# A change to a kernel

A Trainium2 kernel in raw Bass. Each change is traced through the code before it is run; then its result is given, and at the end why.

## The inputs

From the reference program:

~~~python
D_MODEL = 1024
BATCH = 1
SEQ = 128
DEPTH = 2
DEC_BATCH = 1
DEC_SEQ = 512
PAST_LEN = 128
GRID_W = 64
N_DIR = 2
N_ADA = 6
RMS_EPS = 1e-6
N_A_LAYERS = (DEPTH + 1) // 2
N_B_LAYERS = DEPTH // 2
A_HEADS = 8
A_DK = D_MODEL // 16
A_DV = D_MODEL // A_HEADS
A_CHUNK = 64
A_QK = A_HEADS * A_DK
A_V = A_HEADS * A_DV
A_COLS = 2 * A_QK + 2 * A_V + 2 * N_DIR * A_HEADS
B_HEAD_DIM = 64
B_HEADS = D_MODEL // B_HEAD_DIM
B_LORA_W = 64
B_LORA_A = 64
B_LORA_G = 128
B_DECAY_SCALE = 0.606531
B_LN_EPS = 64e-5
D_FF = 128 * ((8 * D_MODEL // 3 + 127) // 128)
N_EXPERTS = 8
TOP_K = 2
D_FF_EXPERT = D_FF // 2
kernel_name = 'bidir_mlstm_rwkv7_prefix_diffusion_step'
~~~

The reference program's inputs, by name, type and shape:

~~~text
x_prompt: float32 [1, 128, 1024]
x_sample: float32 [1, 512, 1024]
state_mlstm_C: float32 [1, 1, 2, 8, 64, 128]
state_mlstm_n: float32 [1, 1, 2, 8, 64]
state_mlstm_m: float32 [1, 1, 2, 8]
state_rwkv_S: float32 [1, 1, 2, 16, 64, 64]
c: float32 [1, 1024]
c_ctx: float32 [1024]
w_ada: float32 [2, 1024, 6144]
b_ada: float32 [2, 6144]
g_norm1: float32 [2, 1024]
g_norm2: float32 [2, 1024]
w_m_in: float32 [1, 1024, 3104]
b_m_in: float32 [1, 3104]
g_m_head: float32 [1, 1024]
w_m_out: float32 [1, 1024, 1024]
mu_rwkv: float32 [1, 6, 1024]
w_rkv: float32 [1, 3, 1024, 1024]
w_decay0: float32 [1, 2, 1024]
w_decay1: float32 [1, 2, 1024, 64]
w_decay2: float32 [1, 2, 64, 1024]
w_iclr0: float32 [1, 2, 1024]
w_iclr1: float32 [1, 2, 1024, 64]
w_iclr2: float32 [1, 2, 64, 1024]
w_gate1: float32 [1, 1024, 128]
w_gate2: float32 [1, 128, 1024]
k_k: float32 [1, 1024]
k_a: float32 [1, 1024]
r_k: float32 [1, 16, 64]
g_ln_x: float32 [1, 1024]
b_ln_x: float32 [1, 1024]
w_rwkv_out: float32 [1, 1024, 1024]
w_ff_gu: float32 [1, 1024, 5632]
w_ff_down: float32 [1, 2816, 1024]
w_router: float32 [1, 1024, 8]
b_router: float32 [1, 8]
w_exp_gu: float32 [1, 8, 1024, 2816]
w_exp_down: float32 [1, 8, 1408, 1024]
g_final: float32 [1024]
~~~

## The kernel

This version passes the check below. Parts that the changes do not touch are left out, as marked.

~~~python
from contextlib import ExitStack
import numpy as np
import concourse.bass as bass
from concourse import mybir
F32 = mybir.dt.float32
ALU = mybir.AluOpType
ACT = mybir.ActivationFunctionType
AX = mybir.AxisListType
P = 128
D = 1024
KT = D // P
LAT, CTX = 512, 128
# ... lines 13 to 16 left out
AH, DK, DV = 8, 64, 128
CH = TOK // P
BH, HD = 16, 64
# ... lines 20 to 58 left out
    def done(self, ins, name):
        assert self.names[self.next] == name, (self.names[self.next], name)
        self.next = (self.next + 1) % len(self.names)
        ins.then_inc(self.sem, 1)
    def wait(self, eng, name, lap=0):
        eng.wait_ge(self.sem, lap * len(self.names) + self.at[name])
# ... lines 65 to 83 left out
    for n, (c, kind) in enumerate(VK):
# ... lines 85 to 95 left out
        pe += ([f"D{u + 1}"] if u + 1 < NU else []) + [f"num{u}"] + ([f"S{u + 1}"] if u + 1 < NU else []) + [f"C{u}"]
        dve += [f"P{u}"] + ([f"mask{u + 1}"] if u + 1 < NU else [])
        if u:
            dve += unit_tail(u - 1)
        if hf and n - 1 in SECOND:
            dve += [f"ms{n - 1}"]
        if hf and n + 2 < len(MGRP):
            pool += [f"ng{n + 2}"]
        if u and (u - 1) // 2 in SECOND:
            pool += [f"add{u - 1}"]
        if hf and n + 2 < len(MGRP):
            pool += [f"kw{n + 2}"]
        if hf == 0 and n - 2 in SECOND:
            pool += [f"hn{n - 2}"]
    dve += unit_tail(NU - 1)
    pool += [f"add{NU - 1}"]
    dve += ["ms9", "hn9"]
    act += ["sq9", "ln9", "rs9"]
    for n in SECOND:
        pe += [f"hT{n}"]
        dve += [f"mo{n}"]
    return pe, act, dve, pool
def unit_tail(u):
    return [f"floor{u}", f"den{u}", f"rden{u}", f"h{u}", f"C{u}"]
def row_norm_act(u):
    n, hf = u // 2, u % 2
    if hf:
        return [f"sq{n - 1}"] if n - 1 in SECOND else []
    return [f"ln{n - 2}", f"rs{n - 2}"] if n - 2 in SECOND else []
LEVELS = (4, 8, 16, 32, 64)
# ... lines 126 to 133 stand in the diff
GRAM = {"pe": [f"{k}{i}" for k, i in PIECES], "act": [f"{k}{i}" for k, i in PIECES if k in BYACT],
        "dve": [f"{k}{i}" for k, i in PIECES if k not in BYACT]}
MASKS = [f"off2{i}" for i in range(3)] + ["off4", "off8", "Ark", "off16", "off32", "off64"]
INV = {"pe": [f"Y2{i}" for i in range(3)] + [f"{ph}{lv}{i}" for lv in LEVELS for ph in ("YTX" if lv < 64 else "YTZ") for i in range(3)],
       "act": [f"{ph}{lv}{i}" for lv in LEVELS for ph in ("TX" if lv < 64 else "TZ") for i in range(3)],
       "dve": [f"Y{lv}{i}" for lv in (2,) + LEVELS for i in range(3)]}
POST = {"pe": [f"WU{i}" for i in range(3)] + [f"PR{i}" for i in range(3)] + ["end"], "act": [f"WU{i}" for i in range(3)],
        "dve": [n for i in range(3) for n in (f"PT{i}", f"RW{i}")]}
RUN = {"f": [(t, t + 1) for t in range(7)], "b": [(17 - t, 16 - t) for t in range(7)], "cf": [(8, 9), (9, None)], "cb": [(19, 18), (18, None)]}
ROWS = [("f", "b", 0), ("cf", "cb", 0), ("f", "b", 1), ("f", "b", 2), ("cf", "cb", 1)] + [("f", "b", t) for t in range(3, 7)]
CHAIN = {"pe": ["in0"] + [n for k, (fa, bd, t) in enumerate(ROWS) for n in ([f"{fa}{t}", f"{bd}{t}"] if k != 1 else []) + (["cf0", "cb0"] if k == 0 else []) + ([f"in{k + 1}"] if 0 < k < 8 else [])] + ["y"], "act": [f"{fa}{t}" for fa, bd, t in ROWS],
         "dve": [f"{bd}{t}" for fa, bd, t in ROWS]}
LAST = {"pe": ["yc", "var"], "act": ["sq", "ln", "std"], "dve": ["y", "yn", "yg"]}
HT = TOK // 2
SEVEN = ("P1", "P2", "P3", "P5", "P4", "P6", "P7")
SUMS = ["S1", "S3", "S4a", "S4", "S2"]
TOKENS = ["T1", "T2", "T4", "T3"]
KEEP = ["C11", "U2", "U4", "C12", "U3", "C21", "C22"]
KEPT_BY = {"P2": "C11", "P3": "C12", "P5": "C22", "P4": "C21", "P6": "U2", "P7": "U3"}
ADD = ["c1lo", "C11", "P3", "P5a", "P5b", "P4", "U2", "m1", "base2", "m2"]
ADDED_BY = {"P2": "C11", "P3": "P3", "P5": "P5b", "P4": "P4", "P6": "U2", "P7": "m2"}
IN_EXTRA = (3, 4, 9, 10, 11, 12)
FF_LAST = 7 * FT
PRODUCTS = ("P1", "P2", "P4", "P6", "P7", "P5", "P3")
FFD_SUMS = ["S1", "S2", "S3", "S4"]
FFD_PARTS = ((0, 4), (4, 8), (8, 11))
FFD_T = [f"T{n}{g}" for g in range(len(FFD_PARTS)) for n in (1, 2, 4, 3)]
FFD = {"act": ["c1"], "dve": ["base1", "C11", "U2", "U3", "base2", "C21", "U4", "C22", "base3", "C12"]}
def build(nc, A):
    with ExitStack() as ctx:
# ... lines 164 to 180 left out
        PS = ctx.enter_context(nc.psum_tensor("PS", [P, 8, 512], F32))
# ... lines 182 to 287 left out
        XX = r(UNITS // 2, 2, 2, HD)
        BY = r(UNITS, HD)
        QM = r(UNITS, 2, HD)
        St = r(UNITS, HD)
# ... lines 292 to 300 left out
        So = tr[:, 12 * TOK + 3 * P:12 * TOK + 4 * P].rearrange("p (d n) -> p d n", d=2)
        pend = tr[:, 12 * TOK + 4 * P:12 * TOK + 4 * P + 2 * UNITS].rearrange("p (a u) -> p a u", a=2)
# ... lines 303 to 308 left out
        WU = XX.rearrange("p m a r n -> p (m a) r n")
        PT = BY
# ... lines 311 to 315 left out
        unit_at = slot_of = lambda v, h: v ^ h
        side = lambda u: heads[u % 2]
        values = lambda u, h: Vt[side(u), u % C64 // 2, h]
        keys = lambda u, h, w: KBt[side(u), u // 2, w, h]
        def Barb(u, h):
            at, far = kbt_at + (u // 2 * 4 + 2 + h) * HD, la_at + slot_of(u, h) * P + HD
            return arena[side(u), at:at + 2 * (far - at)].rearrange("p (a n) -> p a n", a=2)[:, :, 0:HD]
        piece_bank = lambda n: 6 * (n % 2)
# ... lines 324 to 330 left out
        def of_pair(a, i):
            if i == 2:
                return a.rearrange("p (d c) n -> p d c n", d=2)[:, :, 8:10].rearrange("p k r n -> p r k n")
            return a[:, 10 * i:10 * i + 8].rearrange("p (k r) n -> p r k n", r=2)
        def bank_pair(b, i, w):
            n = len(PAIRS[i][0])
            return PS[:, b:b + 2, 0:n * w].rearrange("p r (k m) -> p r k m", k=n)
# ... lines 338 to 391 left out
        BY_VECTOR = (tuple(range(KT)), (1, 3, 5, 7), (), (1, 3, 5, 7))
# ... lines 393 to 416 left out
        gram_pe, gram_act, gram_dve = (Steps(sem(f"gram_{e}"), GRAM[e]) for e in ("pe", "act", "dve"))
        masks = Steps(sem("masks"), MASKS)
        inv_pe, inv_act, inv_dve = (Steps(sem(f"inv_{e}"), INV[e]) for e in ("pe", "act", "dve"))
        post_pe, post_act, post_dve = (Steps(sem(f"post_{e}"), POST[e]) for e in ("pe", "act", "dve"))
        chain_pe, chain_act, chain_dve = (Steps(sem(f"chain_{e}"), CHAIN[e]) for e in ("pe", "act", "dve"))
# ... lines 422 to 452 left out
        base, after = {}, []
# ... lines 454 to 473 left out
        def seven_bank(k, name, first=0):
            b = (first + 7 * k + SEVEN.index(name)) % 6
# ... lines 476 to 489 left out
        def stream(sp, dram, first, count, width):
            n0 = slab_n["sp"]
            def load(k, slot):
                src = dram[k + first] if isinstance(k, int) else dram[bass.ds(k + first, 1)].rearrange("a p n -> p (a n)")
# ... lines 494 to 523 left out
        def mm_tile(pe, a, w, src, kt_n, last_wait=None, each=None):
# ... lines 525 to 548 left out
        def _(sp):
# ... lines 550 to 625 left out
            def st_load(j):
                if j:
                    chain_pe.wait(sp, "y", j - 1)
                for n, u in enumerate((0, 17)):
                    sp.dma_start(St[:, u], A["S0"][j, :, n]).then_inc(st_in, 16)
            rkv_load(0)
            rkv_load(1)
            for j in range(KT):
# ... lines 634 to 639 left out
                chain_act.wait(sp, "cf1", j)
                chain_dve.wait(sp, "cb1", j)
                sp.dma_start(A["S_out"][j], So).then_inc(st_out, 16)
# ... lines 643 to 668 left out
        def _(pool):
# ... lines 670 to 737 left out
            for j in range(KT):
# ... lines 739 to 743 left out
                for i in range(3):
                    gram_dve.wait(pool, f"GB{i}", j)
                    masks.done(pool.tensor_tensor(of_pair(LTm[:, 0], i), of_pair(LA[:, :, 0], i), off2.to_broadcast([P, 2, len(PAIRS[i][0]), HD]), ALU.mult), f"off2{i}")
# ... lines 747 to 772 left out
        def _(pe):
# ... lines 774 to 820 left out
            def norm_tile(n, first):
                return (lambda kt: normed_wait(pe, n, kt)) if first else None
# ... lines 823 to 851 left out
            def normed(n, name, first):
                at = {"P1": 0, "P2": 4}.get(name)
                if not first or at is None:
# ... lines 855 to 1014 left out
            for p in range(4):
                w1, w2, first = ffd_slab(2 * p), ffd_slab(2 * p + 1), p == 0
                slab_wait(pe, FFD0 + 2 * p)
                if first:
# ... lines 1019 to 1021 left out
                if first:
# ... lines 1023 to 1027 left out
                ffd_pe.done(product(ffd_bank(p, "P4"), w2[:, 1], T4d, half_k, (lambda i: fdt.wait(pe, f"T4{part_of(i)}")) if first else None), "P4")
# ... lines 1029 to 1031 left out
                if first:
# ... lines 1033 to 1065 left out
            eye_of = lambda hs: cst("eye64", hs)
# ... lines 1067 to 1082 left out
            def key_norm(j):
                prep_act.wait(pe, "sqk", j)
                if j:
                    prep_act.wait(pe, "a_hi", j)
                prep_pe.done(two(6, cst("headones"), T1), "knorm")
            def gate_mm(j):
                if j:
                    prep_dve.wait(pe, "kmax", j)
                else:
                    prep_act.wait(pe, "a_lo", 0)
                prep_pe.done(product_of(prep_out(j, "gate"), l2_of(j)[:, 2], lhid[:, 2]), "gate")
            def bonus(j):
                prep_act.wait(pe, "gate", j)
                prep_dve.wait(pe, "rkk", j)
                if j:
                    post_dve.wait(pe, "RW2", j - 1)
                else:
                    gram_act.wait(pe, "KB2", 0)
                prep_pe.done(two(6, rk_heads, T5), "bonus")
            def piece(j, n):
                kind, i = PIECES[n]
                b = piece_bank(n)
                if n >= 2:
                    k0, i0 = PIECES[n - 2]
                    (gram_act if k0 in BYACT else gram_dve).wait(pe, f"{k0}{i0}", j)
# ... lines 1108 to 1113 left out
                elif j:
                    post_dve.wait(pe, "RW1", j - 1)
                if kind == "V":
# ... lines 1117 to 1119 left out
                if kind == "KB":
# ... lines 1121 to 1124 left out
                if kind in ("GK", "GB"):
                    prep_dve.wait(pe, "B1" if i else "B0", j)
                    for k in range(len(PAIRS[i][0])):
                        for r in range(2):
                            u = PAIRS[i][r][k]
                            for h, hs in enumerate(heads):
                                m = pe.matmul(PS[token(u, h), b + r, k * P:(k + 1) * P], KBf[hs, unit_at(u, h) // 2, 0 if kind == "GK" else 1, unit_at(u, h) % 2],
                                              QR[hs, unit_at(u, h), 0:2 + j % 2:1 + j % 2], start=True, stop=True)
                if kind == "Q":
                    for k in range(len(PAIRS[i][0])):
                        for r in range(2):
                            u = PAIRS[i][r][k]
                            for h, hs in enumerate(heads):
                                m = pe.matmul(PS[heads[r], b + h, k * HD:(k + 1) * HD], QR[hs, unit_at(u, h), 0], eye_of(hs), start=True, stop=True)
                if kind == "MV":
                    gram_dve.wait(pe, f"GK{i}", j)
                    gram_act.wait(pe, "V0", j)
                    for k in range(len(PAIRS[i][0])):
                        for r in range(2):
                            u = PAIRS[i][r][k]
                            for h, hs in enumerate(heads):
                                m = pe.matmul(PS[heads[r], b + h, k * HD:(k + 1) * HD], MA[token(u, h), u, 0], values(unit_at(u, h), h), start=True, stop=True)
# ... lines 1147 to 1167 left out
                            m = pe.matmul(PS[heads[r], 2 * i + h, k * HD:(k + 1) * HD], LTm[token(v, h), OFF[lv] % 3, v], inverse(v)[token(v, h)], start=True, stop=True)
                inv_pe.done(m, f"Y{lv}{i}")
            def turn_inverse(j, lv, i):
                inv_dve.wait(pe, f"Y{lv}{i}", j)
                for k, v in enumerate(PAIRS[i][0]):
                    m = pe.transpose(PS[:, 2 * i, k * P:(k + 1) * P], XX[:, v // 2, 0].rearrange("p r n -> p (r n)"), cst("ident"))
                inv_pe.done(m, f"T{lv}{i}")
            def double(j, lv, i):
                inv_act.wait(pe, f"T{lv}{i}", j)
                for k in range(len(PAIRS[i][0])):
                    if lv < 64:
                        for r in range(2):
                            v = PAIRS[i][r][k]
                            for h in range(2):
                                m = pe.matmul(PS[token(v, h), 2 * i + r, k * HD:(k + 1) * HD], turned_inverse(v, h), BY[heads[r], beside(v, h)], start=True, stop=True)
                    else:
                        for h in range(2):
                            for r in range(2):
                                v = PAIRS[i][r][k]
                                m = pe.matmul(PS[heads[r], 2 * i + (r ^ h), k * HD:(k + 1) * HD], BY[heads[r], beside(v, h)], turned_inverse(v, h), start=True, stop=True)
                inv_pe.done(m, f"X{lv}{i}" if lv < 64 else f"Z{lv}{i}")
            def solve(j, i):
                inv_act.wait(pe, f"Z64{i}", j)
                for k in range(len(PAIRS[i][0])):
                    for r in range(2):
                        v = PAIRS[i][r][k]
                        for h in range(2):
                            m = pe.matmul(PS[token(v, h), 2 * i + r, k * P:(k + 1) * P], turned_inverse(v, h), QM[heads[r], beside(v, h)].rearrange("p a n -> p (a n)"), start=True, stop=True)
                post_pe.done(m, f"WU{i}")
            def transition(j, i):
# ... lines 1198 to 1206 stand in the diff
                        for h, hs in enumerate(heads):
                            m = pe.matmul(PS[hs, b + r, k * P:(k + 1) * P], WU[side(u), slot_of(u, h), 0], Barb(u, h), start=True, stop=True)
                post_pe.done(m, f"PR{i}")
            def y_at(hs, u):
                c = u % C64
                return PS[hs, 4 + c % 2, (c // 2) * HD:(c // 2 + 1) * HD]
            def y_inputs(j):
                masks.wait(pe, "Ark", j)
                for c in range(C64):
                    for h, hs in enumerate(heads):
                        pe.matmul(y_at(hs, c), values(c, h), MA[side(c), slot_of(c, h), 1], start=c < 2, stop=False)
                for u in range(UNITS):
# ... lines 1219 to 1235 stand in the diff
                    chain_pe.done(m, f"in{n}")
            def chain_step(j, n):
                fa, bd, t = ROWS[n]
                chain_pe.wait(pe, f"in{n}", j)
                for q, run in enumerate((fa, bd)):
                    u = RUN[run][t][0]
# ... lines 1242 to 1248 stand in the diff
                    m = pe.matmul(y_at(hs, u), St[hs, u], QR[hs, u, 1 + par], start=False, stop=u in (10, 7))
                return m
            for which in ("w_lo", "w_hi", "a_lo", "a_hi"):
                lora_mm(0, which)
            key_norm(0)
            gate_mm(0)
            for n in range(len(PIECES)):
                piece(0, n)
                if n == 9:
                    bonus(0)
            for j in range(KT):
                nxt = j + 1 < KT
                par = j % 2
                gram_dve.wait(pe, "GB2", j)
                gram_act.wait(pe, "MV2", j)
                for i in range(3):
                    first_inverse(j, i)
                if nxt:
                    lora_mm(j + 1, "w_lo")
                for lv in LEVELS:
                    for i in range(3):
                        correction(j, lv, i)
                    if nxt and lv < 16:
# ... lines 1272 to 1285 stand in the diff
                    transition(j, i)
                y_inputs(j)
                if nxt:
                    bonus(j + 1)
                pe.wait_ge(st_in, 32 * j + 32)
                post_dve.wait(pe, "RW2", j)
                post_pe.wait(pe, "end", j)
                state_inputs(j, 0)
                for n, (fa, bd, t) in enumerate(ROWS):
                    if fa == "f" or t:
                        chain_step(j, n)
                    if fa == "f":
                        y_state(t)
                        y_state(17 - t)
                        if nxt and t < 6:
                            piece(j + 1, t)
                    if n + 1 < len(ROWS):
                        state_inputs(j, n + 1)
                y_state(18)
                y_state(9)
                chain_act.wait(pe, "f6", j)
                chain_dve.wait(pe, "b6", j)
                y_state(7)
                chain_pe.done(y_state(10), "y")
                for n in range(6, len(PIECES) + 1):
                    if n == 8:
                        last_dve.wait(pe, "y", j)
                        last_pe.done(two(4, cst("center"), y_in(j)), "yc")
                    if n == 10:
                        last_act.wait(pe, "sq", j)
                        last_pe.done(two(2, cst("headmean"), T3), "var")
                    if nxt and n < len(PIECES):
# ... lines 1318 to 1427 left out
            with pe.Else():
                def gate_up(e, first):
                    for k in range(ET):
# ... lines 1431 to 1434 left out
                        if k == 0 and not first:
                            pe.wait_ge(turned_dve, e)
                            pe.wait_ge(turned_act, e * 2)
                        for t in range(2):
                            for kt in range(KT):
                                if first and k == 0 and t == 0 and kt % 2 == 0:
# ... lines 1441 to 1512 left out
        def _(act):
# ... lines 1514 to 1519 left out
            def norm_root(n):
                act.wait_ge(norm_sum, n + 1)
                act.activation(rstd[:], stats, ACT.Ln, bias=cst("eps"), scale=1.0 / D).then_inc(norm_ln, 1)
                act.wait_ge(norm_ln, n + 1)
                act.activation(rstd[:], rstd[:], ACT.Exp, scale=-0.5).then_inc(norm_std, 1)
# ... lines 1525 to 1529 left out
            def copy_rows(group, bank):
# ... lines 1531 to 1533 left out
                act.activation(ada_rows[:, group % 2], PS[:, bank, 0:256], ACT.Copy).then_inc(ada_copied, 1)
            copy_rows(0, 0)
            copy_rows(1, 1)
            def copy_late(group):
                act.wait_ge(ada_used, group + 1)
                act.activation(late_rows[group], late_bank[group], ACT.Copy).then_inc(ada_copied, 1)
            def norm_b(n, buf, layer, which):
                for kt in range(KT):
                    act.wait_ge(norm_x, 8 * n + kt + 1)
                    for s, (lo, hi) in enumerate(HALVES[0:1] if kt in BY_VECTOR[n] else HALVES):
                        act.activation(buf[:, kt, lo:hi], buf[:, kt, lo:hi], ACT.Identity,
                                       bias=mods[:, layer, 3 * which, kt, s:s + 1],
                                       scale=gs[:, layer, which, kt, s:s + 1]).then_inc(norm_done, 2 if kt in BY_VECTOR[n] else 1)
# ... lines 1547 to 1549 left out
            def log_gates():
# ... lines 1551 to 1554 left out
                mact.done(act.activation(tmp_row[R], tmp_row[R], ACT.Exp, scale=-1.0), "expf")
                mact.wait(act, "expf")
                mact.done(act.activation(tmp_row[R], tmp_row[R], ACT.Ln, bias=1.0), "lnf")
            def row_weights():
                mdve.wait(act, "m11")
                mdve.wait(act, "gl")
                mact.done(act.activation(gi[R], gf[R], ACT.Exp, scale=-1.0), "em")
# ... lines 1562 to 1570 left out
            def finish_in(k):
                for n in (2 * k, 2 * k + 1):
                    in_dve.wait(act, "C22" if n % 2 else "C12", k)
                    if n < 18:
                        act.activation(z[:, n], z[:, n], ACT.Copy, scale=DK ** -0.5).then_inc(in_fin, 1)
# ... lines 1576 to 1592 left out
            for n, (c, kind) in enumerate(VK):
                if kind != "k":
                    mpe.wait(act, f"T{n}")
                    dst = vaug[:, c, 4 * int(kind[1]):4 * int(kind[1]) + 4, 0:DV]
                    mact.done(act.activation(dst, PS[:, n % 4, :].rearrange("p (h n) -> p h n", h=4), ACT.Copy), f"T{n}")
# ... lines 1598 to 1604 left out
            def root_rows(n):
                c = MGRP[n][1]
                mdve.wait(act, f"ms{n}")
                mact.done(act.activation(ms[:, c], ms[:, c], ACT.Ln, bias=cst("eps"), scale=1.0 / DV), f"ln{n}")
                mact.wait(act, f"ln{n}")
                mact.done(act.activation(ms[:, c], ms[:, c], ACT.Exp, scale=-0.5), f"rs{n}")
# ... lines 1611 to 1622 left out
            def residual_laps(n, buf, pe_steps, act_steps, dve_steps, u, tiles):
                for k in range(4):
# ... lines 1625 to 1627 left out
                    act_steps.done(act.activation(u[0], seven_bank(k, "P1"), ACT.Copy), "c1")
# ... lines 1629 to 1640 left out
            for k in range(FT):
# ... lines 1642 to 1644 left out
                ffg_act.done(act.activation(ff_u[0], seven_bank(k, "P1"), ACT.Copy), "c1")
# ... lines 1646 to 1649 left out
            for p in range(4):
# ... lines 1651 to 1653 left out
                ffd_act.done(act.activation(c1d, ffd_bank(p, "P1"), ACT.Copy), "c1")
# ... lines 1655 to 1660 left out
            for n in (1, 2, 5, 3):
                on, an = neg[n]
                act.activation(on, an, ACT.Copy, scale=-1.0).then_inc(xx_act, 1)
# ... lines 1664 to 1669 left out
            for k in range(12):
# ... lines 1671 to 1673 left out
                rk_act.done(act.activation(rkv_u[0], seven_bank(k, "P1"), ACT.Copy), "c1")
# ... lines 1675 to 1678 left out
            for t, fn in enumerate((ACT.Tanh, ACT.Copy, ACT.Sigmoid)):
# ... lines 1680 to 1689 left out
            def key_square(j):
# ... lines 1691 to 1693 left out
                prep_act.done(act.activation(T1, rkv[j % 2][:, 1], ACT.Square, scale=vcol("k_k", j)), "sqk")
            def key_rsqrt(j):
                act.preload_act_table_set("natural_log_exp_and_others")
                prep_dve.wait(act, "kmax", j)
                prep_act.done(act.activation(T1, T1, ACT.Ln, scale=2.0 ** 32), "knln")
                prep_act.wait(act, "knln", j)
                prep_act.done(act.activation(T1, T1, ACT.Exp, bias=cst("kk_back"), scale=-0.5), "knorm")
            def decays(j, d):
                prep_dve.wait(act, f"c{d}", j)
                prep_act.done(act.activation(T5, T6, ACT.Exp, scale=-DECAY), f"e1{d}")
            def growths(j, d):
                prep_act.done(act.activation(T6, T6, ACT.Exp, scale=DECAY), f"e2{d}")
            def chunk_ends(j, d):
                prep_act.wait(act, f"e1{d}", j)
                k = 0 if d else 63
                prep_act.done(act.activation(pend[:, j % 2, d * C64:(d + 1) * C64].unsqueeze(2),
                                             T5.rearrange("p (c n) -> p c n", c=C64)[:, :, k:k + 1], ACT.Copy), f"pend{d}")
            def gate(j):
                prep_pe.wait(act, "gate", j)
                prep_dve.wait(act, "b1", j)
                prep_act.done(act.activation(gk[:, j], prep_out(j, "gate"), ACT.Copy), "gate")
            def piece(j, n):
                kind, i = PIECES[n]
                if kind not in BYACT:
                    return
                gram_pe.wait(act, f"{kind}{i}", j)
                if j and kind == "V":
                    chain_pe.wait(act, "y", j - 1)
                b = piece_bank(n)
                if kind == "V":
                    dst, src = Vt.rearrange("p m h n -> p (m h n)"), psf[:, b * 512:b * 512 + TOK]
                elif kind == "KB" and i == 2:
                    dst = KBt.rearrange("p (d m) w h n -> p d m (w h n)", d=2)[:, :, 4]
                    src = PS[:, b, :].rearrange("p (d n) -> p d n", d=2)
                elif kind == "KB":
# ... lines 1729 to 1735 stand in the diff
                    inv_pe.wait(act, f"T{lv}{i}", j)
                    src = PS[:, 2 * i, 0:len(PAIRS[i][0]) * P].rearrange("p (k s n) -> p k s n", s=2, n=HD)
                    inv_act.done(act.activation(pairs_of_group(XX[:, :, 1], i), src, ACT.Copy), f"T{lv}{i}")
            def doubled(j, lv):
                for i in range(3):
                    if lv < 64:
                        inv_pe.wait(act, f"X{lv}{i}", j)
                        inv_act.done(act.activation(pairs_of_group(XX[:, :, 0], i).rearrange("p k r n -> p r k n"), bank_pair(2 * i, i, HD), ACT.Copy), f"X{lv}{i}")
                    else:
                        inv_pe.wait(act, f"Z{lv}{i}", j)
                        inv_act.done(act.activation(pairs_of_group(XX[:, :, 1], i).rearrange("p k s n -> p s k n"), bank_pair(2 * i, i, HD), ACT.Copy), f"Z{lv}{i}")
            def carry(j, n):
# ... lines 1748 to 1754 stand in the diff
            key_rsqrt(0)
            decays(0, 0)
            growths(0, 0)
            chunk_ends(0, 0)
            decays(0, 1)
            growths(0, 1)
            chunk_ends(0, 1)
            gate(0)
            for n in range(len(PIECES)):
                piece(0, n)
            for j in range(KT):
                nxt = j + 1 < KT
                if nxt:
                    act.preload_act_table_set("sigmoid_and_others")
                if nxt:
                    rates(j + 1, "w")
                turned_copies(j, 4)
                if nxt:
                    key_square(j + 1)
                doubled(j, 4)
                if nxt:
                    rates(j + 1, "a")
                turned_copies(j, 8)
                doubled(j, 8)
                if nxt:
                    key_rsqrt(j + 1)
                    decays(j + 1, 0)
                turned_copies(j, 16)
                if nxt:
                    growths(j + 1, 0)
                    chunk_ends(j + 1, 0)
                doubled(j, 16)
                turned_copies(j, 32)
                doubled(j, 32)
                if nxt:
                    decays(j + 1, 1)
                    growths(j + 1, 1)
                    chunk_ends(j + 1, 1)
                turned_copies(j, 64)
                if nxt:
                    gate(j + 1)
                doubled(j, 64)
                for i in range(3):
                    post_pe.wait(act, f"WU{i}", j)
                    post_act.done(act.activation(of_pair(merged(WU), i), bank_pair(2 * i, i, P), ACT.Copy, scale=-1.0), f"WU{i}")
                if j:
                    act.wait_ge(st_out, 16 * j)
                    chain_pe.wait(act, "y", j - 1)
                for n, (fa, bd, t) in enumerate(ROWS):
                    carry(j, n)
# ... lines 1805 to 1811 stand in the diff
                        last_pe.wait(act, "var", j)
                        last_act.done(act.activation(T3, wide(2), ACT.Ln, bias=cst("ln_eps")), "ln")
                        last_act.wait(act, "ln", j)
                        last_act.done(act.activation(T3, T3, ACT.Exp, scale=-0.5), "std")
                    if nxt and n < len(PIECES):
                        piece(j + 1, n)
            residual_laps(3, hn2, ro_pe, ro_act, ro_dve, rout_u, rout_tiles)
            norm_root(3)
            norm_b(3, hn2, 1, 1)
            copy_late(11)
            for n in range(2 * CH):
                act.wait_ge(hnt_t, n + 1)
                act.activation(hnt[:, n // 2, (n % 2) * 512:(n % 2) * 512 + 512], PS[:, 3 + n % 5, :], ACT.Copy).then_inc(hnt_ready, 1)
            act.wait_ge(exp_in, 1)
            act.activation(e12, e12, ACT.Exp).then_inc(exp_done, 1)
            act.wait_ge(xg_t, 2)
            act.activation(ga2_turned[0:2 * KT], PS[0:2 * KT, 3, 0:P], ACT.Copy).then_inc(exp_done, 1)
            act.wait_ge(routes_ready, 1)
            dense = act.value_load(rows_i[0:1, 2 * CH:2 * CH + 1], min_val=0, max_val=1)
            with act.If(dense):
                credit(act, free["cb"], 3)
                for e in range(NE):
                    act.wait_ge(cb_full, e + 1)
                    act.activation(cb[:, e], acc(e % 3), ACT.Copy).then_inc(free["cb"], 1)
                with act.Fori(0, NE) as e:
                    for f in range(ET):
                        tile_done(act, "moe", e * 30 + 2 * f)
                        act.activation(sg[:, f % RING], acc((2 * f) % 3), ACT.Silu).then_inc(free["moeg"], 1)
                norm_a(4, hn2, x_done)
            with act.Else():
# ... lines 1842 to 1851 left out
                def expert(e, after):
# ... lines 1853 to 1855 left out
                    if after:
                        act.wait_ge(turn_t, e * 3 + 1)
                        act.activation(xe[:, 0:4, 0:P], PS[:, TURN_BANKS[0], :].rearrange("p (t n) -> p t n", t=4), ACT.Copy).then_inc(turned_act, 1)
                        act.wait_ge(turn_t, e * 3 + 3)
                        rest = PS[:, TURN_BANKS[2], :].rearrange("p (j q n) -> p q j n", j=4, q=2)
                        act.activation(xe[:, :, P:CAP].rearrange("p (q j) n -> p q j n", q=2), rest, ACT.Copy).then_inc(turned_act, 1)
# ... lines 1862 to 1864 left out
                    for half in range(2):
                        act.wait_ge(down_rows, e * 2 + (half + 1))
                        act.activation(yo[:, 0, half * 512:half * 512 + 512], PS[:, ROWS_BANK[half], :], ACT.Copy).then_inc(yo_act, 1)
# ... lines 1868 to 1875 left out
                for i in (0, 2):
                    act.wait_ge(xg_t, i + 1 + (i > 0))
                    src = PS[:, (1, 2, 6, 7)[i], :].rearrange("p (t n) -> p t n", t=2)[:, :, 0:CAP]
                    act.activation(xe[:, 2 * i:2 * i + 2], src, ACT.Copy).then_inc(xe_act, 1)
# ... lines 1880 to 1889 left out
                for c in range(CH):
# ... lines 1891 to 1893 left out
                    act.activation(token_ms[:, c:c + 1], token_ms[:, c:c + 1], ACT.Ln, bias=cst("eps"), scale=1.0 / D).then_inc(tok_steps, 1)
                    act.wait_ge(tok_steps, 3 * c + 2)
                    act.activation(token_ms[:, c:c + 1], token_ms[:, c:c + 1], ACT.Exp, scale=-0.5).then_inc(tok_steps, 1)
        @block.vector
        def _(dve):
# ... lines 1899 to 1959 left out
            def other_blocks(k, out1, out2, u, pe_steps, dve_steps, bias=None):
# ... lines 1961 to 1968 left out
                if bias is None:
# ... lines 1970 to 2023 left out
            def ada_columns(group, bank=None):
                dve.wait_ge(ada_t, group + 1)
                src = (late_turned[group] if bank is None else PS[:, bank, 0:256]).rearrange("p (h q r) -> p q h r", h=2, q=4)[:, :, :, 0:2]
# ... lines 2027 to 2374 left out
            def features(j, d):
# ... lines 2376 to 2378 left out
                    prep_dve.wait(dve, "kk", j)
                else:
                    prep_dve.wait(dve, "B0", j)
                prep_dve.wait(dve, f"kd{d}", j)
                prep_dve.done(dve.tensor_tensor(T8, gk[:, j] if d else T8, T0, ALU.mult), f"b{d}")
                prep_act.wait(dve, f"e1{d}", j)
                prep_dve.done(dve.tensor_tensor(QR[:, half(d), 1 + j % 2], ch(rkv[j % 2][:, 0]), ch(T5), ALU.mult), f"R{d}")
                to, frm, edge = (slice(0, HD - 1), slice(1, HD), slice(HD - 1, HD)) if d else (slice(1, HD), slice(0, HD - 1), slice(0, 1))
                dve.tensor_tensor(QR[:, half(d), 0, to], ch(T0)[:, :, to], ch(T5)[:, :, frm], ALU.mult)
                prep_dve.done(dve.tensor_copy(QR[:, half(d), 0, edge], ch(T0)[:, :, edge]), f"Q{d}")
                prep_act.wait(dve, f"e2{d}", j)
                prep_dve.done(dve.tensor_tensor(pairs_of(d, 0), by_two(T9 if d else T3), by_two(T6), ALU.mult), f"K{d}")
                prep_dve.wait(dve, f"b{d}", j)
                prep_dve.done(dve.tensor_tensor(pairs_of(d, 1), by_two(T8), by_two(T6), ALU.mult), f"B{d}")
            def bonus_keys(j):
                prep_dve.wait(dve, "B1", j)
                prep_dve.done(dve.tensor_tensor(T3, T3, T9, ALU.add), "kds")
                if j:
                    prep_pe.wait(dve, "bonus", j - 1)
                prep_dve.done(dve.tensor_scalar(rk_heads, cst("headones"), vcol("r_k", j), None, ALU.mult), "rk")
                prep_act.wait(dve, "pend1", j)
                prep_dve.wait(dve, "kds", j)
                prep_dve.done(dve.tensor_tensor(T5, rkv[j % 2][:, 0], T3, ALU.mult), "rkk")
            def bonus(j):
                prep_pe.wait(dve, "bonus", j)
                prep_dve.done(dve.tensor_tensor(rkv[j % 2][:, 0], wide(6), rkv[j % 2][:, 2], ALU.mult), "yb")
            def piece(j, n):
                kind, i = PIECES[n]
                if kind in BYACT:
                    return
# ... lines 2409 to 2414 stand in the diff
                else:
                    m = within[:, i:i + 1].unsqueeze(1).to_broadcast([P, 2, 4, P])
                gram_dve.done(dve.tensor_tensor(dst, src, m, ALU.mult), f"{kind}{i}")
            def carry(j, n):
# ... lines 2419 to 2425 stand in the diff
                    if lv == 2 and i == 0 and j:
                        chain_pe.wait(dve, "y", j - 1)
                    out = of_pair(BY, i) if lv > 2 else pairs_of_group(XX[:, :, 0], i).rearrange("p k r n -> p r k n")
                    inv_dve.done(dve.tensor_tensor(out, eyes(i), bank_pair(2 * i, i, HD), ALU.subtract), f"Y{lv}{i}")
            log_decay(0, 0)
            rate(0, 0)
            key_max(0)
            features(0, 0)
            log_decay(0, 1)
# ... lines 2435 to 2443 stand in the diff
                corrected(j, 4)
                if nxt:
                    log_decay(j + 1, 0)
                corrected(j, 8)
                if nxt:
                    rate(j + 1, 0)
                    key_max(j + 1)
                corrected(j, 16)
                if nxt:
                    features(j + 1, 0)
                corrected(j, 32)
                if nxt:
                    log_decay(j + 1, 1)
                    rate(j + 1, 1)
# ... lines 2458 to 2471 stand in the diff
                for n, (fa, bd, t) in enumerate(ROWS):
                    carry(j, n)
                    if nxt and fa == "f" and t < 6:
                        piece(j + 1, t)
                chain_pe.wait(dve, "y", j)
                by_parity = lambda a: a.rearrange("p (k r n) -> p r k n", r=2, n=HD)
                last_dve.done(dve.tensor_tensor(by_parity(y_in(j)), PS[:, 4:6, 0:5 * HD].rearrange("p r (k n) -> p r k n", k=5), by_parity(rkv[j % 2][:, 0]), ALU.add), "y")
                if not nxt:
                    sums_ahead(RO0, 0, ro_pe, ro_sums)
                for n in range(6, len(PIECES) + 1):
                    if n == 13:
                        last_act.wait(dve, "std", j)
                        last_dve.done(dve.scalar_tensor_tensor(out=y_normed(j), in0=wide(4), scalar=vcol("ln_g", j), in1=T3, op0=ALU.mult, op1=ALU.mult), "yn")
                        last_dve.wait(dve, "yn", j)
                        last_dve.done(dve.scalar_tensor_tensor(out=gk[:, j], in0=y_normed(j), scalar=vcol("ln_b", j), in1=gk[:, j], op0=ALU.add, op1=ALU.mult), "yg")
                    if nxt and n < len(PIECES):
                        piece(j + 1, n)
            last_dve.wait(dve, "yg", KT - 1)
            token_sums(gk, rout_t, ro_tok, 0, 0, ro_pe)
            for k in range(4):
                residual_pair(k, 1, 2, rout_u, RO0, 4, ro_pe, ro_act, ro_dve, ro_sums, rout_tiles, 3, hn2)
            norm_v(3, hn2, (1, 1))
            br = vcol("b_router", 0, NE)
            cd = cst("code").unsqueeze(1).to_broadcast([P, CH, NE])
            dve.wait_ge(logits_rows, 1)
            dve.tensor_copy(logit_rows[0:NE], psf[0:NE, 0:TOK]).then_inc(logits_copied, 1)
            dve.wait_ge(logits_full, 1)
            link(dve.tensor_tensor(lg, PS[:, 2, 0:CH * NE].rearrange("p (c e) -> p c e", c=CH),
                                   br.unsqueeze(1).to_broadcast([P, CH, NE]), ALU.add))
            wide_ = lambda a: a.unsqueeze(2).to_broadcast([P, CH, NE])
# ... lines 2502 to 2675 left out
def layout(i):
# ... lines 2677 to 2683 left out
    for kind in range(2):
        for d in range(2):
            src = 3072 + kind * 16 + d * AH
            dst = kind * P + d * 32
            wi[:, dst:dst + AH], bi[dst:dst + AH] = win[:, src:src + AH], bin_[src:src + AH]
# ... lines 2689 to 2705 left out
    S = a["state_rwkv_S"][0, 0].reshape(2, KT, 2, HD, HD)
# ... lines 2707 to 2731 left out
    S = r["S_out"].reshape(KT, 2, HD, 2, HD).transpose(3, 0, 1, 4, 2)
# ... lines 2733 to 2750 left out
~~~

## The check

Each version is built for the chip and then run in the instruction-level simulator with its race detector on. The run must end, and the outputs must be finite and agree with the reference within bounds. A version can fail by a data race, a semaphore race, a deadlock, NaN or inf, wrong values, a read of memory that it has not written, or a refusal by the build. The simulator fills memory that was never written with NaN and refuses most reads of bytes that still belong to an earlier tile.

## Change 1, to the kernel above

~~~diff
--- before.py
+++ after.py
@@ -126,8 +126,8 @@
 OFF = {2: 0, 4: 1, 8: 2, 16: 3, 32: 4, 64: 5}
 UNITS = 2 * C64
 PAIRS = (((0, 2, 4, 6), (1, 3, 5, 7)), ((10, 12, 14, 16), (11, 13, 15, 17)), ((8, 18), (9, 19)))
-PIECES = [(k, i) for i in range(3) for k in ("GK", "GB")] + [("V", 0)] + [("KB", i) for i in range(3)] + [(k, i) for i in range(3) for k in ("Q", "MV")]
-BYACT = ("V", "KB", "Q", "MV")
+PIECES = [(k, i) for i in range(3) for k in ("GK", "GB")] + [("V", 0)] + [("KB", i) for i in range(3)] + [(k, i) for k in ("Q", "MV") for i in range(3)]
+BYACT = ("V", "KB", "MV")
 PREP = {"pe": ["w_lo", "w_hi", "a_lo", "a_hi", "knorm", "gate", "bonus"],
         "act": ["w_lo", "w_hi", "sqk", "a_lo", "a_hi", "knln", "knorm", "e10", "e20", "pend0", "e11", "e21", "pend1", "gate"],
         "dve": ["c0", "f0", "kd0", "kmax", "kk", "b0", "R0", "Q0", "K0", "B0", "c1", "f1", "kd1", "b1", "R1", "Q1", "K1", "B1", "kds", "rk", "rkk", "yb"]}
@@ -1198,9 +1198,7 @@
                 post_act.wait(pe, f"WU{i}", j)
                 if i == 0 and j + 1 < KT:
                     prep_act.wait(pe, "gate", j + 1)
-                if i == 2:
-                    post_dve.wait(pe, "RW0", j)
-                b = (6, 0, 6)[i]
+                b = (6, 0, 2)[i]
                 for k in range(len(PAIRS[i][0])):
                     for r in range(2):
                         u = PAIRS[i][r][k]
@@ -1219,17 +1217,19 @@
                     for h, hs in enumerate(heads):
                         m = pe.matmul(y_at(hs, u), WU[side(u), slot_of(u, h), 1], LA[side(u), slot_of(u, h), 1], start=False, stop=False)
                 post_pe.done(m, "end")
+            def sum_of(hs, q, n):
+                return PS[hs, 2 + q, n % 2 * HD:(n % 2 + 1) * HD]
             def state_inputs(j, n):
                 fa, bd, t = ROWS[n]
                 for run in ((fa, bd) if RUN[fa][t][0] % 2 or n == 1 else (bd, fa)):
                     u, q = RUN[run][t][0], int(run == bd)
-                    if n:
-                        (chain_dve if q else chain_act).wait(pe, f"{ROWS[n - 1][q]}{ROWS[n - 1][2]}", j)
+                    if n > 1:
+                        (chain_dve if q else chain_act).wait(pe, f"{ROWS[n - 2][q]}{ROWS[n - 2][2]}", j)
                     first = run[0] == "c" and t == 0
                     for h, hs in enumerate(heads):
-                        pe.matmul(PS[hs, 2 + q, 0:HD], keys(u, h, 0), values(u, h), start=True, stop=False)
+                        pe.matmul(sum_of(hs, q, n), keys(u, h, 0), values(u, h), start=True, stop=False)
                     for h, hs in enumerate(heads):
-                        m = pe.matmul(PS[hs, 2 + q, 0:HD], keys(u, h, 1), WU[side(u), slot_of(u, h), 1], start=False, stop=first)
+                        m = pe.matmul(sum_of(hs, q, n), keys(u, h, 1), WU[side(u), slot_of(u, h), 1], start=False, stop=first)
                     if first:
                         chain_pe.done(m, f"{run}{t}")
                 if not first:
@@ -1242,7 +1242,7 @@
                     if t:
                         (chain_dve if q else chain_act).wait(pe, f"{run}{t - 1}", j)
                     for hs in heads:
-                        m = pe.matmul(PS[hs, 2 + q, 0:HD], PT[hs, u], St[hs, u], start=False, stop=True)
+                        m = pe.matmul(sum_of(hs, q, n), PT[hs, u], St[hs, u], start=False, stop=True)
                     chain_pe.done(m, f"{run}{t}")
             def y_state(u):
                 for hs in heads:
@@ -1272,14 +1272,14 @@
                         lora_mm(j + 1, {4: "w_hi", 8: "a_hi"}[lv])
                     for i in range(3):
                         turn_inverse(j, lv, i)
+                    if nxt and lv == 8:
+                        key_norm(j + 1)
+                    if nxt and lv == 16:
+                        gate_mm(j + 1)
                     for i in range(3):
                         double(j, lv, i)
                     if nxt and lv == 4:
                         lora_mm(j + 1, "a_lo")
-                    if nxt and lv == 8:
-                        key_norm(j + 1)
-                    if nxt and lv == 16:
-                        gate_mm(j + 1)
                 for i in range(3):
                     solve(j, i)
                 for i in range(3):
@@ -1729,7 +1729,7 @@
                     dst = KBt[:, 5 * i:5 * i + 4].rearrange("p m w h n -> p (m w h n)")
                     src = psf[:, b * 512:b * 512 + 1024]
                 else:
-                    dst, src = of_pair(QM[:, :, int(kind == "MV")], i), bank_pair(b, i, HD)
+                    dst, src = of_pair(QM[:, :, 1], i), bank_pair(b, i, HD)
                 gram_act.done(act.activation(dst, src, ACT.Copy), f"{kind}{i}")
             def turned_copies(j, lv):
                 for i in range(3):
@@ -1748,7 +1748,7 @@
                 run, bd, t = ROWS[n]
                 u, to = RUN[run][t]
                 chain_pe.wait(act, f"{run}{t}", j)
-                chain_act.done(act.activation(So[:, 0] if to is None else St[:, to], PS[:, 2, 0:HD], ACT.Copy, scale=pend[:, j % 2, u:u + 1]), f"{run}{t}")
+                chain_act.done(act.activation(So[:, 0] if to is None else St[:, to], PS[:, 2, n % 2 * HD:(n % 2 + 1) * HD], ACT.Copy, scale=pend[:, j % 2, u:u + 1]), f"{run}{t}")
             rates(0, "w")
             key_square(0)
             rates(0, "a")
@@ -1805,7 +1805,7 @@
                     if nxt and fa == "f" and t < 6:
                         piece(j + 1, t)
                 for n in range(6, len(PIECES) + 1):
-                    if n == 9:
+                    if n == 8:
                         last_pe.wait(act, "yc", j)
                         last_act.done(act.activation(T3, wide(4), ACT.Square), "sq")
                     if n == 11:
@@ -2409,6 +2409,9 @@
                 gram_pe.wait(dve, f"{kind}{i}", j)
                 if j and n == 0:
                     post_pe.wait(dve, "end", j - 1)
+                if kind == "Q":
+                    gram_dve.done(dve.tensor_copy(of_pair(QM[:, :, 0], i), bank_pair(piece_bank(n), i, HD)), f"{kind}{i}")
+                    return
                 src, dst = bank_pair(piece_bank(n), i, P), of_pair(merged(MA if kind == "GK" else LA), i)
                 if i == 2:
                     m = within.unsqueeze(1).to_broadcast([P, 2, 2, P])
@@ -2419,7 +2422,7 @@
                 fa, run, t = ROWS[n]
                 u, to = RUN[run][t]
                 chain_pe.wait(dve, f"{run}{t}", j)
-                chain_dve.done(dve.tensor_scalar(So[:, 1] if to is None else St[:, to], PS[:, 3, 0:HD], pend[:, j % 2, u:u + 1], None, ALU.mult), f"{run}{t}")
+                chain_dve.done(dve.tensor_scalar(So[:, 1] if to is None else St[:, to], PS[:, 3, n % 2 * HD:(n % 2 + 1) * HD], pend[:, j % 2, u:u + 1], None, ALU.mult), f"{run}{t}")
             def corrected(j, lv):
                 for i in range(3):
                     inv_pe.wait(dve, f"Y{lv}{i}", j)
@@ -2435,9 +2438,10 @@
             rate(0, 1)
             features(0, 1)
             for n in range(len(PIECES)):
+                if n == 10:
+                    bonus_keys(0)
+                    bonus(0)
                 piece(0, n)
-            bonus_keys(0)
-            bonus(0)
             for j in range(KT):
                 nxt = j + 1 < KT
                 corrected(j, 2)
@@ -2458,14 +2462,14 @@
                 corrected(j, 64)
                 if nxt:
                     features(j + 1, 1)
+                    bonus_keys(j + 1)
                 for i in range(3):
                     post_pe.wait(dve, f"PR{i}", j)
-                    src = bank_pair((6, 0, 6)[i], i, P)
+                    src = bank_pair((6, 0, 2)[i], i, P)
                     rr = of_pair(QR[:, :, 1 + j % 2], i)
                     post_dve.done(dve.tensor_tensor(of_pair(PT, i), eyes(i), src[:, :, :, 0:HD], ALU.add), f"PT{i}")
                     post_dve.done(dve.tensor_tensor(rr, rr, src[:, :, :, HD:P], ALU.add), f"RW{i}")
                 if nxt:
-                    bonus_keys(j + 1)
                     bonus(j + 1)
                 if j:
                     dve.wait_ge(st_out, 16 * j)
~~~

### Trace

1. Hunks in order.
- PIECES becomes GK/GB ×3, V0, KB0-2, Q0-2, MV0-2. Q leaves BYACT, so GRAM["dve"] gains three names and GRAM["act"] loses three.
- `transition`: PR2 moves from bank pair 6/7 to 2/3, and its RW0 wait is dropped.
- `sum_of`: chain sums use two 64-column halves of banks 2 and 3, by row parity. The `state_inputs` wait goes from row n-1 to row n-2.
- `chain_step` uses the same half.
- `key_norm` and `gate_mm` move ahead of `double`.
- The ACT `piece` writes only QM[:, :, 1].
- The ACT `carry` reads its half of bank 2.
- `sq` moves from n == 9 to n == 8.
- The DVE `piece` copies Q into QM[:, :, 0].
- The DVE `carry` reads its half of bank 3.
- At j = 0, `bonus_keys` and `bonus` move to n == 10 of the piece loop.
- DVE tail: `bonus_keys(j + 1)` goes before the PT/RW loop, and `src` uses (6, 0, 2).

2. Piece order. The indices are 0-5 GK/GB, 6 V0, 7 KB0, 8 KB1, 9 KB2, 10 Q0, 11 Q1, 12 Q2, 13 MV0, 14 MV1, 15 MV2. The count stays at 16. `6 * (n % 2)` puts Q0 in bank pair 0/1, Q1 in 6/7, Q2 in 0/1 and MV0 in 6/7. On PE, piece 12 waits for Q0 on `gram_dve`, 13 for Q1, 14 for Q2 and 15 for MV0 on `gram_act`. The choice `gram_act if k0 in BYACT else gram_dve` follows the new BYACT, and waits go by name, so the counts agree.

3. Does `solve` read QM[:, :, 0] before DVE has written it? PE piece 14 has waited for Q2, which follows Q0 and Q1 on DVE. `solve` comes later on PE, so it is ordered. In the other direction, Q of j+1 waits on `gram_pe` after `solve(j)`, and matmuls complete in program order. `tensor_copy` from PSUM on VectorE is a legal read, with matching [P, 2, k, 64] views. Earlier users of the QM bytes, from previous phases, are in left-out lines.

4. Does the new order lock in the tail of lap j? PE runs pieces 6 and 7, yc at n = 8, pieces 8 and 9, then at n = 10 waits for sq. ACT copies V0 and KB0, takes sq at n = 8 after yc, then KB1 and KB2. PE piece 8 needs only V0. PE then issues var and Q0, and ACT waits for var at n == 11. DVE drains Q0-Q2 before its wait for std at n == 13. MV0 needs Q1, which is already drained. No cycle appears.

5. First lap on DVE: pieces 0-5, nothing for 6-9, then `bonus_keys(0)` and `bonus(0)`, then Q0. PE issues `bonus(0)` after piece 9, waiting for KB2 on ACT, so DVE gets its increment. Whether piece 11 waits for yb before writing bank 6 lies in left-out lines 1108-1113, which the diff does not alter.

6. PR2 in banks 2/3. `solve` used banks 2/3 for WU1, and ACT's WU1 drain precedes WU2, which `transition(j, 2)` awaits. DVE reads `bank_pair(2, 2, P)`. `state_inputs(j, 0)` writes banks 2/3 only after `post_dve.wait(pe, "RW2", j)`. PR0 in 6 and PR1 in 0 are separate, so the dropped RW0 wait has no bank left to guard.

7. The moved matmuls. `key_norm(j + 1)` at level 8 needs sqk, issued on ACT after the level-4 turned copies, and a_hi, issued after doubled 4. PE has issued a_lo and a_hi by then. `gate_mm(j + 1)` at level 16 needs kmax, which DVE issues before `corrected(j, 16)`; PE's turn at level 16 already waited for Y16. Neither locks. The `prep_out` banks are not printed.

8. `bonus_keys(j + 1)` earlier: it needs pend1 from ACT, which comes before the level-64 turned copies, and B1 from `features` just ahead. It writes T3, rk_heads and T5. T5's ACT reader is covered by the pend1 wait. The lap-order names kds, rk, rkk, yb stay in sequence.

9. Chain halves: accumulation bits. `start=True` clears the whole 2 KiB bank on the quadrants written, per the PSUM page of the Trainium skill. Does the start of row n+1 break row n? PE order is `chain_step(j, n)`, then y_state and a piece, then `state_inputs(j, n + 1)`. Row n's sum is complete by then, and only bits are cleared, not data. The two heads sit in partitions 0-63 and 64-127, distinct quadrants. Values survive.

10. Chain halves: who reads while PE writes? Row 0: `chain_step(j, 0)` ends with f0 and b0. ACT `carry(j, 0)` then reads `PS[:, 2, 0:64]`, and DVE reads `PS[:, 3, 0:64]`. PE issues `y_state(0)`, `y_state(17)`, piece 0 of j+1, then `state_inputs(j, 1)`. Its guard is now `if n > 1`, so for n = 1 there is no wait. It writes columns 64:128 of banks 2 and 3 on all partitions. Bytes differ, but bank and quadrants are the same.

11. Does anything between order PE after ACT's carry 0? `y_state` has no wait. Piece 0 or 1 may carry a hidden wait, but the printed ones are on post_dve RW1 (piece 0) and prep_dve B0, issued before the carries. Piece t ≥ 2 waits for DVE piece t-2, which belongs to an earlier row than carry t. None involves `chain_act` of the row being carried.

12. Middle row n = 5, run f3/b3: `chain_step(j, 5)` increments, and ACT reads bank 2 columns 64:128. `state_inputs(j, 6)` waits for `ROWS[4]`, cf1 and cb1, which precede carry 5. PE writes columns 0:64 of bank 2 while ACT may still be reading. The first PE wait for f3 is in the later `chain_step(j, 6)`. Last: `state_inputs(j, 8)` waits for row 6 while row 7 is being carried. The overlap recurs in each row.

13. The PSUM page says engines collide by bank × quadrant, that TensorE writes against ScalarE or VectorE reads at disjoint columns of one bank raise PSUM_COLLISION, and that the hardware does not stall. The old wait on row n-1 had ordered this pair, and the diff removed it. The remaining waits protect bytes only.

14. Weighing: the waits found form no cycle, and the Q move and PR2 move close on printed lines. The fault met first is `state_inputs(j, 1)` writing banks 2 and 3 with nothing ordering it against the row-0 carries on ACT and DVE. It holds for every row. Values would likely agree if only bytes were compared, so the remaining doubt is whether the race detector judges by bank. The forecast is a PSUM bank conflict reported as a data race.

Verdict before the run: it fails with a data race (chance of passing: 27 in 100).

### Result

The version failed with a data race.

~~~text
PsumBankConflict: PSUM bank conflict (core 0): PE WRITE(PS) and the earlier Activation READ(PS) both use PSUM bank 2, partitions 0-31, and nothing orders them: the earlier instruction is Activation instruction #357 and engine PE is only synchronized with Activation instructions through #356.
Prior Instruction I-15996 : ACT Activation wait:S[chain_pe]>=2 out=[dt.float32@arena_set+24384:[[34560, 128], [1, 64]]] in=[dt.float32@PS_set+1024:[[4096, 128], [1, 64]], 0, dt.float32@ring_set+8192:[[8448, 128], [1, 1]], 0] func=ActivationFunctionType.Copy  update:S[chain_act]++1
Current Instruction I-5455 :  PE Matmult out=[dt.float32@PS_set+1088:[[4096, 64], [1, 64]]] in=[dt.float32@ring_set+7552:[[8448, 64], [1, 64]], dt.float32@arena_set+9984:[[34560, 64], [1, 64]]] start_tensor_calc=True stop_tensor_calc=False tile_size=(64, 64) tile_position=(0, 0) 
~~~

## Trying a fix

Steps 10 and 13 found this: Activation instruction #357 (chain_pe>=2, PS+1024) is carry row 0, and the PE write at PS+1088 is row 1 in bank 2's other half. The guard must await row n - 1; all other banks are occupied by `y_at` and pieces.

~~~diff
--- before.py
+++ after.py
@@ -1224,6 +1224,6 @@
                 for run in ((fa, bd) if RUN[fa][t][0] % 2 or n == 1 else (bd, fa)):
                     u, q = RUN[run][t][0], int(run == bd)
-                    if n > 1:
-                        (chain_dve if q else chain_act).wait(pe, f"{ROWS[n - 2][q]}{ROWS[n - 2][2]}", j)
+                    if n:
+                        (chain_dve if q else chain_act).wait(pe, f"{ROWS[n - 1][q]}{ROWS[n - 1][2]}", j)
                     first = run[0] == "c" and t == 0
                     for h, hs in enumerate(heads):
~~~

Each write to bank 2 or 3 by `state_inputs` now follows the carry of the previous row on ACT or DVE, for every row. The waits name increments that precede them, so no cycle arises, and the column halves, the Q copies, PR2 in banks 2/3 and the moved steps stay. The doubt left is a second fault in left-out lines, such as the bank guard around the first-lap bonus or earlier users of QM. Chance of passing: 82 in 100.

The patched version passed the check.

The patch cures the fault: each PE write that `state_inputs` makes to banks 2 and 3 from row 1 on again comes after the read by ACT or DVE of the row before, and the check passed; the patched version was not run on a chip. It gives up the overlap of row n's inputs with the carry of row n-1, so the column halves no longer serve it. "for every row" is false for row 0, which skips `if n:` and relies on `post_dve.wait(pe, "RW2", j)`. The forecast's remaining doubt guessed at left-out lines.

## Why change 1 failed

By the PSUM page of the Trainium skill, engines must be kept apart by bank and quadrant, so disjoint columns do not separate them. Before the change, `if n:` with `ROWS[n - 1]` gave that order on both banks. On a chip the harm comes where the accesses coincide: the page measures a TensorE write against a ScalarE or VectorE read as PSUM_COLLISION, with wrong data read. This kernel's timing there was not run.

The trace in hindsight. Steps 10 to 13 decided it; their core finding, a missing order in bank 2 between `carry` and the next `state_inputs`, holds.

Step 12's "recurs in each row" and step 14's "holds for every row" are false. Row 8 is the last of nine and no `state_inputs` follows it in the lap; before `last_pe` writes there, `chain_act.wait(pe, "f6", j)` and `chain_dve.wait(pe, "b6", j)` cover it. Eight rows are exposed. Step 9's order on PE is not that of every row: row 1 has no `chain_step`, its sums being completed in `state_inputs(j, 1)`, and rows 1 and 4 have no `y_state` or piece; its conclusion stands. The message names only the ACT side; bank 3 against DVE follows from the same guard in the code.

The result settles step 14's doubt: the detector judges by bank. Step 4's "needs only V0" rested partly on left-out lines in the KB branch. The patched version keeps the Q move, PR2 in banks 2/3, the column halves and the reordered DVE tail, and it passed.

To carry over. When a change double-buffers a PSUM accumulator by columns and relaxes a wait to two rows back, check whether both halves share a bank and quadrant: the next TensorE write must still be ordered after the other engine's read there.
